# A change to a kernel

A Trainium2 kernel in raw Bass. Each change is traced through the code before it is run; then its result is given, and at the end why.

## The inputs

From the reference program:

~~~python
D_MODEL = 1024
BATCH = 1
SEQ = 512
DEPTH = 2
A_HEAD_DIM = 64
A_Q_HEADS = 8
A_KV_HEADS = 2
WINDOW = 128
ROPE_THETA = 10000.0
B_HEADS = 4
B_HEAD_DIM = 128
B_CONV = 4
B_CHUNK = 64
LRU_WIDTH = D_MODEL
LRU_BLOCKS = 4
LRU_CONV = 4
LRU_C = 8.0
D_FF = 4 * D_MODEL
A_Q_W = A_Q_HEADS * A_HEAD_DIM
A_KV_W = A_KV_HEADS * A_HEAD_DIM
B_W = B_HEADS * B_HEAD_DIM
HYB_SPLITS = (A_Q_W, A_KV_W, A_KV_W, 3 * B_W, B_W, B_HEADS, B_HEADS)
HYB_PROJ = A_Q_W + 2 * A_KV_W + 4 * B_W + 2 * B_HEADS
MIX_W = A_Q_W + B_W
N_HYB = (DEPTH + 1) // 2
N_REC = DEPTH // 2
DN_ALPHA = (2 * DEPTH) ** 0.25
DN_BETA = (8 * DEPTH) ** -0.25
LN_EPS = 1e-5
NORM_EPS = 1e-6
HEAD_DIM = 64
A_GROUPS = ((128, 1), (512, 4), (2048, 16))
A_HEADS_PER_GROUP = 4
A_HEADS = A_HEADS_PER_GROUP * len(A_GROUPS)
A_WIDTH = A_HEADS * HEAD_DIM
B_HEADS_2 = D_MODEL // HEAD_DIM
B_WIDTH = B_HEADS_2 * HEAD_DIM
N_A = DEPTH // 2
N_B = DEPTH - N_A
D_FF_2 = 2816
CONV_W = 3
ROPE_DIM = HEAD_DIM // 4
BLK = 128
def setup_inputs(seed=0):
    out = dict(first_inputs(seed))
    for name, value in second_inputs(seed + 1).items():
        if name != "x":
            out[name + "_2"] = value
    return out
def setup_inputs(seed=0):
    import zlib
    import numpy as np
    out = dict(_drawn_inputs(seed))
    spreads = {}
    factors = {'hyb_sinks': 26.336,
     'hyb_a_log': 3.104,
     'hyb_norm_w': 23.337,
     'rec_b_a': 51.386,
     'rec_b_x': 8.0,
     'conv_b_2': 4.932}
    for name, (base, spread) in spreads.items():
        noise = np.random.default_rng([zlib.crc32(name.encode()), seed]).standard_normal(out[name].shape)
        drawn = base * np.exp(spread * noise) if base else spread * noise
        out[name] = __import__('jax').numpy.asarray(drawn.astype(out[name].dtype))
    for name, factor in factors.items():
        out[name] = (out[name] * factor).astype(out[name].dtype)
    return out
~~~

## The kernel

This version passes the check below. Parts that the changes do not touch are left out, as marked.

~~~python
import numpy as np
import concourse.bass as bass
from concourse import mybir
from contextlib import ExitStack
from itertools import chain
F = mybir.dt.float32
R = mybir.dt.float32r
B16 = mybir.dt.bfloat16
ACT = mybir.ActivationFunctionType
ALU = mybir.AluOpType
AXX = mybir.AxisListType.X
T = 512
# ... lines 13 to 17 left out
    ("rcw", 32), ("rcb", 8), ("rba", 8), ("rbx", 8), ("lam", 8),
    ("bf", 1), ("fcw", 264), ("fcb", 88),
]
VEC_AT = {}
_n = 0
for _name, _k in VEC_SIZES:
    VEC_AT[_name] = _n
    _n += _k
# ... lines 26 to 32 stand in the diff
    for name, k in parts:
        out[name] = (at, k)
        at += k
    return out, at
QKV_ORDER = [0, 1, 12, 13, 2, 9, 14, 15, 10, 11, 16, 17, 3, 4, 5, 6, 7, 8]
HYB_ORDER = [1, 2, 3, 0] + list(range(4, 17)) + [21, 22] + list(range(17, 21))
KVF_ORDER = [0, 1, 2, 3, 4, 11, 12, 5, 6, 13, 14, 7, 8, 15, 16, 9, 10]
PARTS = (8, 8, 6)
# ... lines 41 to 72 left out
    def at(self, key, by=1):
        self.n += by
        self.value[key] = self.n
        return self.sem, by
    def at_all(self, keys):
        self.n += len(keys)
        for key in keys:
# ... lines 80 to 84 left out
    def wait_ge(self, signal, key):
        if self.e is COUNT:
            return
        value = signal.value[key]
        if self.met.get(signal, 0) < value:
            self.met[signal] = value
            self.e.wait_ge(signal.sem, value)
class Count:
    def then_inc(self, sem, by):
        return self
# ... lines 95 to 100 left out
def build_program(nc, D):
    with ExitStack() as ctx:
        def sb(name, shape, dt=F):
            return ctx.enter_context(nc.sbuf_tensor(name, shape, dt))
        signals = []
        def signal(name):
            signals.append(Signal(ctx.enter_context(nc.semaphore("s_" + name))))
# ... lines 108 to 128 left out
        ident, ones, onesd = cst["ident"], cst["ones"], cst["onesd"]
# ... lines 130 to 134 left out
        at0, n0 = places(C0)
        at2, n2 = places(C2)
        def vec(name, i=0, n=1, lo=0, hi=128):
            a = VEC_AT[name] + i
            return VEC[lo:hi, a:a + n]
        def c_of(base, at, name, lo=0, hi=128):
            a, k = at[name]
            return base[lo:hi, a:a + k]
        def c0(name, lo=0, hi=128):
            return c_of(Yf, at0, name, lo, hi)
        def c2(name, lo=0, hi=128):
            return c_of(ARf[:, 18 * T:], at2, name, lo, hi)
# ... lines 147 to 157 left out
        for u, (name, at, kb) in enumerate(PLAN):
# ... lines 159 to 184 left out
        def split_lo(dve, upto):
            for u in range(dve.units, min(upto, len(PLAN))):
                n, s = PLAN[u][2] * 128, u % NW
                dve.wait_ge(w_hi, u)
                if u == GATE_UNIT:
                    gate, cut = gate_cut(s)
                    dve.e.tensor_tensor(cut[:, :, 64:100], gate[:, :, 0:36], f32(cut[:, :, 0:36]), ALU.subtract).then_inc(*w_lo.at(u))
                    continue
                dve.e.tensor_tensor(WL[:, s, 0:n], RAW[:, s, 0:n], f32(WH[:, s, 0:n]), ALU.subtract).then_inc(*w_lo.at(u))
# ... lines 194 to 377 left out
        def rstd_act(act, out, var, scale, eps, own):
            act.e.activation(out, var, ACT.Ln, bias=eps, scale=scale).then_inc(*act_own.at(own))
# ... lines 380 to 393 left out
        def stats_end_dve(dve, n, v):
# ... lines 395 to 397 left out
            dve.e.tensor_tensor(S2[:, h], PS[b][:, h], S1[:, h], ALU.subtract).then_inc(*dve_own.at(("var", n, v)))
# ... lines 399 to 411 left out
        def center_dve(dve, n, i, v):
# ... lines 413 to 416 left out
            dve.e.tensor_tensor(TM[:, 3 + i % 3, h], X[:, i, h], PS[b][:, h], ALU.subtract).then_inc(*ln_c.at((n, i, v)))
        def layer_norm_dve(dve, n, v, between):
            stage, h = LN[n][3], HALF[v]
            for i in range(11):
# ... lines 421 to 423 left out
                if 0 <= m:
                    dve.wait_ge(x_hi, input_key(stage, m, v))
                    dve.wait_ge(x_norm, (n, m, v))
                    if n < 3:
                        dve.e.tensor_tensor(XL[:, m, h], X[:, m, h], f32(XH[:, m, h]), ALU.subtract).then_inc(*x_lo.at(input_key(stage, m, v)))
                    else:
                        dve.e.scalar_tensor_tensor(XL[:, m, h], X[:, m, h], vec("ng", m), f32(XH[:, m, h]),
                                                   ALU.mult, ALU.subtract).then_inc(*x_lo.at(input_key(stage, m, v)))
# ... lines 432 to 439 left out
        def layer_norm_act(act, n, v, between):
            name, l, _, stage = LN[n]
            h = HALF[v]
            for m in range(8):
# ... lines 444 to 446 left out
                if n < 3:
                    input_free(act, stage, v)
                    act.e.activation(XH[:, m, h], t, ACT.Identity, bias=b, scale=g).then_inc(*x_hi.at(input_key(stage, m, v)))
                act.e.activation(X[:, m, h], t, ACT.Identity, bias=b, scale=g).then_inc(*x_norm.at((n, m, v)))
                if n == 3:
                    input_free(act, stage, v)
                    act.wait_ge(x_norm, (n, m, v))
                    act.e.activation(XH[:, m, h], X[:, m, h], ACT.Copy, scale=vec("ng", m)).then_inc(*x_hi.at(input_key(stage, m, v)))
# ... lines 455 to 503 left out
        def rms_add_on_dve(dve, n, v, between):
            h = HALF[v]
            gi, gj, stage = ADD_ON[n]
            def low(i):
                m = i - 2
                if m >= 0:
                    dve.wait_ge(x_hi, input_key(stage, m, v))
                    dve.e.scalar_tensor_tensor(XL[:, m, h], X[:, m, h], vec("ng", gj + m), f32(XH[:, m, h]),
                                               ALU.mult, ALU.subtract).then_inc(*x_lo.at(input_key(stage, m, v)))
                between(i)
            rms_add_dve(dve, n, v, gi, low)
        def rms_add_on_act(act, n, v, between):
            _, gj, stage = ADD_ON[n]
            for m in range(8):
                act.wait_ge(*X_ADDED[n][v][m])
                input_free(act, stage, v)
                act.e.activation(XH[:, m, HALF[v]], X[:, m, HALF[v]], ACT.Copy, scale=vec("ng", gj + m)).then_inc(*x_hi.at(input_key(stage, m, v)))
# ... lines 521 to 620 left out
        def start_pool(pool):
# ... lines 622 to 624 left out
            pool.e.dma_start(CST[:, :], D["small"]).then_inc(*c_cst.at(0, 16))
            pool.e.dma_start(Yf[:, 0:n0], D["c0"]).then_inc(*c_c0.at(0, 16))
# ... lines 627 to 642 left out
        def start_dve(dve):
            dve.e.memset(EPS5, 1e-5)
            dve.e.memset(EPS6, 1e-6).then_inc(*eps_set.at(0))
            def x(m):
                dve.wait_ge(x_hi, ("hyb", m))
                dve.e.tensor_tensor(XL[:, m, :], X[:, m, :], f32(XH[:, m, :]), ALU.subtract).then_inc(*x_lo.at(("hyb", m)))
            def weights(u, i):
                h = HALVES[i]
                dve.wait_ge(w_hi if i else half_hi, u)
                dve.e.tensor_tensor(WL[:, u, h], RAW[:, u, h], f32(WH[:, u, h]), ALU.subtract).then_inc(*(w_lo if i else half_lo).at(u))
# ... lines 653 to 664 left out
        def conv_act(act, key, dst, ps, w, taps, first, u):
            act.wait_ge(unit_done, u)
            act.e.activation(dst, ps, ACT.Identity, bias=first, scale=w(taps - 1)).then_inc(*cv_act.at(key))
# ... lines 668 to 675 left out
        def softplus_act(act, own, out, x, tmp, ready):
# ... lines 677 to 681 left out
            act.e.activation(u, u, ACT.Exp, scale=-1.0).then_inc(*gate_act.at((own, "exp")))
# ... lines 683 to 719 left out
        def rope_act(act, key, u, b, dst, scale, view=lambda bank: bank):
            act.wait_ge(unit_done, u)
            act.e.activation(dst, view(PS[b][:, :]), ACT.Copy, scale=scale).then_inc(*rp_in.at(key))
        def rope_pool(pool, key, dst, cos, turned=rp_rot):
            pool.wait_ge(turned, key)
            pool.e.tensor_tensor(dst, dst, cos, ALU.mult).then_inc(*rp_cos.at(key))
# ... lines 726 to 728 left out
        def rope_dve(dve, key, dst, sin, tmp, turned=rp_rot):
            dve.wait_ge(turned, key)
            dve.e.tensor_tensor(tmp, tmp, sin, ALU.mult).then_inc(*rp_sin.at(key))
# ... lines 732 to 809 left out
        def mlp_dve(dve, l, take):
            w1, w2 = UNIT[f"w1_{l}"], UNIT[f"w2_{l}"]
            for what, q in MLP_PARTS:
                o = 16 * (q % 2)
                for m in range(8):
                    if what == "up":
# ... lines 816 to 820 left out
                        dve.e.tensor_tensor(H[:, o + 8 + m, :], h, f32(H[:, o + m, :]), ALU.subtract).then_inc(*h_lo.at((l, q, m)))
# ... lines 822 to 880 left out
        def ffn_act(act, l, n):
# ... lines 882 to 891 left out
            for what, q in FFN_PARTS:
                if what == "up":
                    for m in range(PARTS[q]):
                        for s in range(2):
# ... lines 896 to 903 left out
                            act.e.activation(pair[s], TM[:, 6 + s, :], ACT.Identity, bias=vec("fcb", 44 * l + blk),
                                             scale=vec("fcw", 132 * l + 3 * blk + 2)).then_inc(*f_a.at((l, q, m, s)))
# ... lines 906 to 921 left out
        def ffn_dve(dve, l, n, take):
# ... lines 923 to 932 left out
            def finish(q, m):
# ... lines 934 to 940 left out
                dve.e.tensor_tensor(H[:, o + 8 + m, :], g, f32(H[:, o + m, :]), ALU.subtract).then_inc(*h_lo.at((l, "f", q, m)))
# ... lines 942 to 1068 left out
        slide = Yf[:, 3328:3456].bitcast(B16)
# ... lines 1070 to 1077 left out
        def turn_sp(sp, r):
# ... lines 1079 to 1083 left out
            for q in range(4):
                mine, other = slice(32 * q, 32 * q + 32), slice(32 * (q ^ 1), 32 * (q ^ 1) + 32)
                sp.e.dma_start(hyb_tmp(r)[mine, :], QKA[r][other, :]).then_inc(*hyb_turn[r % 2].at(("hyb", r) if q == 3 else ("part", r, q), 16))
# ... lines 1087 to 1156 left out
        def hybrid_in_act(act):
# ... lines 1158 to 1171 left out
            for i in range(12):
# ... lines 1173 to 1177 left out
                if i == 3:
                    act.wait_ge(gate_dve, "beta row")
# ... lines 1180 to 1192 left out
            act.e.activation(PICK, c0("sel"), ACT.Copy).then_inc(*act_own.at("pick"))
            act.e.activation(slide, c0("slide"), ACT.Copy).then_inc(*act_own.at("slide"))
            def finish(m):
# ... lines 1196 to 1201 left out
                act.e.activation(rs, rs, ACT.Exp, scale=-0.5).then_inc(*nm_rs.at(m))
# ... lines 1203 to 1241 left out
        def hybrid_in_dve(dve):
# ... lines 1243 to 1256 left out
            for i in range(12):
                split_for(split_lo, dve, us, i + 1, 2)
                if i == 3:
                    dve.wait_ge(ev_act, us[3])
                    dve.e.tensor_tensor(BR[0:4, :], PS[6][0:4, :], GATES[0:4, :], ALU.add).then_inc(*gate_dve.at("beta row"))
                    dve.e.scalar_tensor_tensor(GROW[0], PS[6][32:36, :], vec("dtb", 0, 1, 32, 36), GATES[32:36, :],
                                               ALU.add, ALU.add).then_inc(*gate_dve.at("decay row"))
# ... lines 1264 to 1270 left out
            def pieces(key, out, at, row, rest, piece, ready):
# ... lines 1272 to 1274 left out
                dve.e.tensor_copy(out[p0:p0 + 4, :], row).then_inc(*dve_own.at((key, "piece 0")))
                yield
                dve.wait_ge(dve_own, (key, "piece 0"))
                dve.e.tensor_tensor(rest, row, out[p0:p0 + 4, :], ALU.subtract).then_inc(*dve_own.at((key, "rest 0")))
# ... lines 1279 to 1284 left out
                dve.e.tensor_tensor(rest, rest, piece, ALU.subtract).then_inc(*dve_own.at((key, "rest 1")))
# ... lines 1286 to 1340 left out
        def window_pe(pe):
            def scores(s):
                j, n = WIN[s]
                k0, nk = win_keys(s)
                pe.wait_ge(act_own, "slide")
                pe.wait_ge(rp_out, ("hyb", 1 + j))
                for hp in range(2):
# ... lines 1348 to 1351 left out
                    pe.e.matmul(PS[4 + hp][:, 0:nk], identb, slide[:, 256 - nk:256], start=True, stop=False)
                for hp in range(2):
                    lo = 64 * hp
                    pe.e.matmul(PS[4 + hp][:, 0:nk], QA[j][lo:lo + 64, 128 * n:128 * n + 128], KA[lo:lo + 64, 128 * k0:128 * n + 128],
                                start=False, stop=True).then_inc(*at_s.at((s, hp)))
            def turn(s):
# ... lines 1358 to 1361 left out
                for hp in range(2):
                    pe.wait_ge(at_n, (s, hp))
                    for x in range(win_keys(s)[1] // 128):
                        at = 256 * hp + 128 * x
                        mm = pe.e.transpose(PS[6][:, at:at + 128], win_p(s, hp)[:, 128 * x:128 * x + 128], ident)
                mm.then_inc(*at_t.at(s))
            def out(s):
# ... lines 1369 to 1377 left out
                for x in range(nk // 128):
                    for hp in range(2):
                        lo = 64 * hp
                        mm = pe.e.matmul(PS[7][lo:lo + 64, 128 * n:128 * n + 128], VA[:, 128 * (k0 + x) + lo:128 * (k0 + x) + lo + 64],
# ... lines 1382 to 1391 left out
        def window_dve(dve):
            for i in range(len(WIN) + 3):
                if i == 2:
                    rope_dve(dve, ("hyb", 4), QKA[4], c0("sin"), hyb_tmp(4), hyb_turn[0])
# ... lines 1396 to 1413 left out
                if 0 <= i - 3 and WIN[i - 3][1] == 3:
                    j = WIN[i - 3][0]
                    dve.wait_ge(x_hi, ("hwo", j))
                    dve.e.tensor_tensor(XL[:, j, :], QA[j], f32(XH[:, j, :]), ALU.subtract).then_inc(*x_lo.at(("hwo", j)))
                yield
        def window_act(act):
            for i in range(len(WIN) + 3):
                if 0 <= i - 1 < len(WIN):
                    s = i - 1
                    act.wait_ge(at_r, (s, "1/l"))
                    for hp in range(2):
                        act.e.activation(win_p(s, hp), win_p(s, hp), ACT.Copy, scale=win_cols(s, 4)[:, hp:hp + 1]).then_inc(*at_n.at((s, hp)))
# ... lines 1426 to 1454 left out
        bgcol = COL[:, 64:80].rearrange("p (c h) -> p c h", c=4)
        spare = [sl(24 + i) for i in range(8)] + [TM[:, 5, :], TM[:, 6, :], TM[:, 7, :], Y[:, 7, :]]
        def by4(t):
            return t.rearrange("p (c i) -> p c i", c=4)
        def each(m):
            return m[:, None, :].broadcast_to([128, 4, 128])
        def along(v, h):
            return v[:, :, h:h + 1].broadcast_to([128, 4, 128])
# ... lines 1463 to 1474 stand in the diff
        KB = [sl(22), sl(23), TM[:, 2, :], TM[:, 3, :]]
        def delta_gates_pe(pe, h):
            for key, b, rows in (("g", 4, GP), ("b", 5, BP)):
                claim(pe, b)
                pe.wait_ge(act_own, "pick")
                pe.wait_ge(hyb_pieces, key)
                pe.e.matmul(PS[b][:, :], PICK[:, 128 * h:128 * h + 128], rows, start=True, stop=True).then_inc(*d_pe[h].at(key))
            pe.until[4], pe.until[5] = [(d_act[h], "gl")], [(d_dve[h], "kb")]
        def delta_gates_act(act, h):
            _, _, _, _, _, _, d_, _, f_ = delta_tiles(h)
            gl, kt = COL[:, 80 + 4 * h:84 + 4 * h], COL[:, 100 + 4 * h:104 + 4 * h]
            act.wait_ge(d_dve[h], "d0")
            act.e.activation(f_, PS[4][:, :], ACT.Exp).then_inc(*d_act[h].at("eg"))
# ... lines 1488 to 1491 left out
        def delta_gates_dve(dve, h):
# ... lines 1493 to 1496 left out
            dve.e.tensor_tensor(kt, PS[4][:, 127:T:128], gcol[:, :, h], ALU.subtract)
            dve.e.tensor_tensor(by4(d_), by4(PS[4][:, :]), along(gcol, h), ALU.subtract).then_inc(*d_dve[h].at("d0"))
# ... lines 1499 to 1502 left out
        def delta_gates_pool(pool, h):
            _, _, _, _, _, _, d_, e_, _ = delta_tiles(h)
            pool.wait_ge(d_act[h], "dc")
            pool.e.tensor_tensor(by4(d_), by4(d_), each(c0("mi")), ALU.mult).then_inc(*d_pool[h].at("m1"))
            pool.wait_ge(d_pool[h], "m1")
            pool.e.tensor_tensor(by4(e_), by4(d_), each(c0("ms")), ALU.mult).then_inc(*d_pool[h].at("m2"))
        def delta_pe(pe, h):
            P, Q, K, V, a_, c_, d_, e_, f_ = delta_tiles(h)
            did, dve, act, pool = d_pe[h], d_dve[h], d_act[h], d_pool[h]
            def four(key, a, b):
                for gs in CH:
                    mm = pe.e.matmul(P[:, gs], a[:, gs], b[:, gs], start=True, stop=True)
                mm.then_inc(*did.at(key))
            def turn(key, a):
# ... lines 1517 to 1531 stand in the diff
            pe.wait_ge(dve, "kb")
            pe.wait_ge(dve, "qk")
            four("kk", K, KB[h])
            yield
            pe.wait_ge(dve, "at")
            turn("tk", K)
            yield
# ... lines 1539 to 1563 stand in the diff
            pe.wait_ge(pool, "ka")
            pe.wait_ge(act, "fd")
            pe.wait_ge(dve, ("T", 6))
            four("w", a_, f_)
            yield
            for c, gs in enumerate(CH):
                so, sn, vn = delta_state(a_, c)
                pe.wait_ge(dve, ("oc", c - 1) if c else "nw")
                mm = pe.e.matmul(P[:, 0:128], f_[:, gs], V[:, gs], start=True, stop=c == 0)
                if c:
                    pe.wait_ge(dve, ("S", c - 1))
                    mm = pe.e.matmul(P[:, 0:128], c_[:, gs], so, start=False, stop=True)
# ... lines 1576 to 1578 left out
                if c:
                    pe.e.matmul(P[:, 256:384], so, Q[:, gs], start=True, stop=False)
                mm = pe.e.matmul(P[:, 256:384], vn, d_[:, gs], start=c == 0, stop=True)
                if c < 3:
                    pe.wait_ge(pool, "kl")
                    mm = pe.e.matmul(P[:, 128:256], e_[:, gs], vn, start=True, stop=True)
# ... lines 1585 to 1587 left out
            pe.wait_ge(act, "sq")
            pe.e.matmul(P, ones, a_, start=True, stop=True).then_inc(*did.at("n"))
            pe.until[h] = [(act, "ln")]
            yield
        def delta_act(act, h):
            P, Q, K, V, a_, c_, d_, e_, f_ = delta_tiles(h)
            pe, did, dve, pool = d_pe[h], d_act[h], d_dve[h], d_pool[h]
            yield
# ... lines 1596 to 1611 stand in the diff
            yield
            act.wait_ge(pe, "n")
            act.e.activation(c_, P, ACT.Ln, bias=EPS6, scale=1.0 / 128).then_inc(*did.at("ln"))
            act.wait_ge(did, "ln")
            act.e.activation(c_, c_, ACT.Exp, scale=-0.5).then_inc(*did.at("rs"))
        def delta_dve(dve, h):
            P, Q, K, V, a_, c_, d_, e_, f_ = delta_tiles(h)
            pe, act, did, pool = d_pe[h], d_act[h], d_dve[h], d_pool[h]
            gl = COL[:, 80 + 4 * h:84 + 4 * h]
            dve.wait_ge(pe, "kq")
            dve.wait_ge(pool, "m2")
            dve.e.tensor_tensor(d_, P, d_, ALU.mult).then_inc(*did.at("qk"))
            yield
            dve.wait_ge(pe, "kk")
            dve.e.tensor_tensor(c_, P, e_, ALU.mult).then_inc(*did.at("at"))
            yield
# ... lines 1628 to 1666 stand in the diff
            yield
            for c, gs in enumerate(CH):
                so, sn, vn = delta_state(a_, c)
                dve.wait_ge(pe, ("u", c))
                dve.e.tensor_copy(vn, P[:, 0:128]).then_inc(*did.at(("v", c)))
                yield
                dve.wait_ge(pe, ("o", c))
                if c == 0:
                    dve.e.tensor_copy(sn, P[:, 128:256]).then_inc(*did.at(("S", c)))
                elif c < 3:
                    dve.wait_ge(act, "gl")
                    dve.wait_ge(did, ("S", c - 1))
                    dve.e.scalar_tensor_tensor(sn, so, gl[:, c:c + 1], P[:, 128:256], ALU.mult, ALU.add).then_inc(*did.at(("S", c)))
                dve.e.tensor_copy(Q[:, gs], P[:, 256:384]).then_inc(*did.at(("oc", c)))
# ... lines 1681 to 1685 left out
            dve.e.scalar_tensor_tensor(e_, e_, vec("hnw"), c_, ALU.mult, ALU.mult).then_inc(*did.at("y"))
            dve.wait_ge(did, "y")
            dve.e.tensor_copy(XH[:, 4 + h, :], e_).then_inc(*did.at("hi"))
            dve.wait_ge(did, "hi")
            dve.e.tensor_tensor(XL[:, 4 + h, :], e_, f32(XH[:, 4 + h, :]), ALU.subtract).then_inc(*x_lo.at(("hwo", 4 + h)))
        def delta_pool(pool, h):
            P, Q, K, V, a_, c_, d_, e_, f_ = delta_tiles(h)
            pe, act, dve, did = d_pe[h], d_act[h], d_dve[h], d_pool[h]
            pool.wait_ge(act, "eg")
            pool.wait_ge(pe, "kq")
            pool.e.tensor_tensor(Q, Q, f_, ALU.mult).then_inc(*did.at("qg"))
# ... lines 1697 to 1703 stand in the diff
            for _ in range(11):
                yield
            pool.wait_ge(pe, ("s", 6))
            pool.wait_ge(act, "kc")
            pool.e.tensor_tensor(by4(a_), by4(K), along(bgcol, h), ALU.mult).then_inc(*did.at("ka"))
            pool.wait_ge(act, "kt")
            pool.wait_ge(act, "fd")
            kt = COL[:, 100 + 4 * h:104 + 4 * h]
            pool.e.tensor_tensor(by4(e_), by4(K), kt[:, :, None].broadcast_to([128, 4, 128]), ALU.mult).then_inc(*did.at("kl"))
# ... lines 1713 to 1717 left out
            pool.e.tensor_tensor(e_, Q, Z[h], ALU.mult).then_inc(*did.at("gated"))
# ... lines 1719 to 1747 left out
        def hybrid_mix_pool(pool):
# ... lines 1749 to 1753 left out
            rope_pool(pool, ("hyb", 4), QKA[4], c0("cos"), hyb_turn[0])
# ... lines 1755 to 1762 left out
        def recurrent_pe(pe):
# ... lines 1764 to 1770 left out
            for half in range(2):
                for which in range(2):
                    u = rwg[2 * half + which]
                    pe.wait_ge(w_lo, u)
                    for mo in range(4):
                        m, b = 4 * half + mo, i % 4
                        claim(pe, b)
                        for k in range(2):
                            kk = 2 * (m // 2) + k
                            pe.wait_ge(g_x, kk)
                            mm = three(pe, PS[b][:, :], u, 2 * mo + k, H[:, 16 + kk, :], H[:, 24 + kk, :], k == 0, k == 1)
                        if mo == 3:
# ... lines 1783 to 1790 left out
        def recurrent_act(act):
# ... lines 1792 to 1800 left out
            for half in range(2):
                for which in range(2):
                    u = rwg[2 * half + which]
                    if i:
                        split_hi(act, u + AHEAD)
                    for mo in range(4):
                        m, b = 4 * half + mo, i % 4
# ... lines 1808 to 1810 left out
                        if mo == 3:
# ... lines 1812 to 1820 left out
            def decay(m):
# ... lines 1822 to 1824 left out
                act.e.activation(RB[m], RA[m], ACT.Tanh, scale=P8[:, m:m + 1]).then_inc(*r_t.at(m))
                act.e.activation(RA[m], RA[m], ACT.Exp, scale=NL[:, m:m + 1]).then_inc(*r_a.at(m))
# ... lines 1827 to 1869 left out
        def x_split_dve(dve, m):
            dve.wait_ge(x_hi, ("gate", m))
            dve.e.tensor_tensor(H[:, 24 + m, :], XR[m], f32(H[:, 16 + m, :]), ALU.subtract).then_inc(*g_x.at(m))
        def recurrent_dve(dve):
# ... lines 1874 to 1904 left out
            def low(m):
                dve.wait_ge(x_hi, ("rwo", m))
                dve.e.tensor_tensor(REC_LO[m], XR[m], f32(REC_HI[m]), ALU.subtract).then_inc(*x_lo.at(("rwo", m)))
# ... lines 1908 to 1945 left out
        LG, LEAST, SUM = [sl(i)[0:4, :] for i in (22, 23, 10)], DK[0][0:4, :], DK[1][0:4, :]
# ... lines 1947 to 1996 left out
        def dil_scores_pe(pe, d):
            jb, ns = DIL[d]
            blocks, width = dil_blocks(d)
# ... lines 2000 to 2015 left out
            for i, (n, cols, q, k, k0) in enumerate(blocks):
                for hp in range(2):
                    lo = 64 * hp
# ... lines 2019 to 2147 left out
        def dil_exp_act(act, d):
            blocks, _ = dil_blocks(d)
# ... lines 2150 to 2165 left out
        def dilated_in_act(act):
            us0 = UNIT["qkv"]
            for i, (us, banks, what, jb) in enumerate(QKV_UNITS):
# ... lines 2169 to 2174 left out
                elif what == "v":
# ... lines 2176 to 2184 left out
                    if jb == 3:
# ... lines 2186 to 2193 left out
                        for g in range(3):
                            act.e.activation(WG[g], (c2("cos", 0, 36), c2("sin", 0, 36), DK[5][0:36, :])[g], ACT.Copy, scale=0.0).then_inc(*dl_g.at(("zero", g)))
# ... lines 2196 to 2212 left out
        def dil_max_dve(dve, d):
            jb, ns = DIL[d]
            blocks, width = dil_blocks(d)
# ... lines 2216 to 2223 left out
        def dilated_in_dve(dve):
            us0, sin = UNIT["qkv"], c2("sin")
# ... lines 2226 to 2230 left out
            def rope_sin(i):
# ... lines 2232 to 2234 left out
                dve.e.tensor_tensor(beside4(tmp, jb), beside4(tmp, jb), apart(sin, jb), ALU.mult).then_inc(*rp_sin.at(key))
# ... lines 2236 to 2244 left out
            def first_three():
# ... lines 2246 to 2248 left out
                dve.e.tensor_tensor(sin, sin, RQ, ALU.mult).then_inc(*dve_own.at("sin / rms"))
                dve.wait_ge(dve_own, "sin / rms")
# ... lines 2251 to 2253 left out
                dve.wait_ge(pool_own, "cos / rms")
                dve.e.tensor_tensor(rotated(what, jb), rotated(what, jb), c2("cos"), ALU.mult).then_inc(*rp_cosd.at(("dil", what, jb)))
# ... lines 2256 to 2294 left out
        def dil_shift_dve(dve):
# ... lines 2296 to 2304 left out
            for g in range(3):
                dve.e.tensor_tensor(LG[g].rearrange("p (i r) -> p i r", r=4), least, by_token(PS[4 + g], g),
                                    ALU.subtract).then_inc(*dl_r.at(("shift", g)))
        def dil_sums_dve(dve):
            total = SUM.rearrange("p (i r) -> p i r", r=4)
            part = LEAST.rearrange("p (i r) -> p i r", r=4)
# ... lines 2311 to 2320 left out
        def dil_weights_act(act):
# ... lines 2322 to 2324 left out
            act.e.activation(LEAST, LEAST, ACT.Exp, scale=-1.0).then_inc(*act_own.at("1/sum"))
            for g in range(3):
                act.wait_ge(dl_r, ("weight", g))
                act.wait_ge(dl_g, ("zero", g))
# ... lines 2329 to 2337 left out
        def dil_rest_dve(dve):
            for g in range(3):
                dve.wait_ge(dl_g, ("high", g))
                dve.e.tensor_tensor(WG[g][32:36, :], LG[g], f32(WG[g][0:4, :]), ALU.subtract).then_inc(*dl_low.at(g))
# ... lines 2342 to 2344 left out
        def dilated_in_pool(pool):
            pool.wait_ge(c_c2, 0)
            pool.wait_ge(st_r, ("ln", "x"))
            pool.e.tensor_tensor(c2("cos"), c2("cos"), RQ, ALU.mult).then_inc(*pool_own.at("cos / rms"))
            pool.wait_ge(pool_own, "cos / rms")
# ... lines 2350 to 2352 left out
        def dilated_mix_pe(pe):
            pe.until[4], pe.until[5], pe.until[6] = [[(dl_r, ("sum", g))] for g in range(3)]
            ahead = beside(pe, UNIT["woa"][:3], OUT_BANKS["woa"], XHS[:6], XLS[:6], ready_of("woa", 6))
            for jb in range(6):
# ... lines 2357 to 2364 left out
                for d in [d for d in range(8) if DIL[d][0] == jb]:
                    for n, cols, q, k, k0 in dil_blocks(d)[0]:
                        nb = (cols.stop - cols.start) // 128
                        for x in range(nb):
                            for hp in range(2):
                                lo = 64 * hp
# ... lines 2371 to 2399 left out
        def dilated_mix_dve(dve):
            for jb in range(6):
# ... lines 2402 to 2405 left out
                dve.e.tensor_tensor(XL[:, jb, :], DQ[jb], f32(XH[:, jb, :]), ALU.subtract).then_inc(*x_lo.at(("woa", jb)))
# ... lines 2407 to 2438 left out
        def fox_scores_pe(pe, s):
            jb, n = FOX[s]
            nk = 128 * (n + 1)
            for hp in range(2):
                lo = 64 * hp
# ... lines 2444 to 2455 left out
            for hp in range(2):
                lo = 64 * hp
# ... lines 2458 to 2470 left out
        def fox_out_pe(pe, jb, ns):
# ... lines 2472 to 2477 left out
            for n in ns:
                s = 4 * jb + n
                for x in range(n + 1):
                    for hp in range(2):
                        lo = 64 * hp
# ... lines 2483 to 2624 left out
        def fox_rest_dve(dve, jb):
            dve.wait_ge(x_hi, ("wob", jb))
            dve.e.tensor_tensor(OUT_LO[jb], FQ[jb], f32(OUT_HI[jb]), ALU.subtract).then_inc(*x_lo.at(("wob", jb)))
        def gate_pieces_dve(dve):
# ... lines 2629 to 2633 left out
            for i in range(3):
                dve.e.tensor_copy(PIECE[:, i, :], CR).then_inc(*gate_dve.at(("piece", i)))
                dve.wait_ge(gate_dve, ("piece", i))
                if i < 2:
                    dve.e.tensor_tensor(CR, CR, PIECE[:, i, :], ALU.subtract).then_inc(*gate_dve.at(("rest", i)))
                    dve.wait_ge(gate_dve, ("rest", i))
        def fox_in_dve(dve):
# ... lines 2641 to 2649 left out
            for m in range(8):
# ... lines 2651 to 2654 left out
                dve.e.tensor_tensor(XL[:, m, :], GAINED[m], f32(XH[:, m, :]), ALU.subtract).then_inc(*x_lo.at(("kvf", m)))
# ... lines 2656 to 2877 left out
        block = ctx.enter_context(nc.Block())
        @block.sync
        def _(eng):
            sync_engine(lane(eng))
        @block.tensor
        def _(eng):
            tensor_engine(lane(eng))
        @block.scalar
        def _(eng):
            scalar_engine(lane(eng))
        @block.vector
        def _(eng):
            vector_engine(lane(eng))
        @block.gpsimd
        def _(eng):
            gpsimd_engine(lane(eng))
def shape_constants():
    f = np.float32
    idx = np.arange(128)
    small = np.zeros((4, 128, 128), f)
    small[0] = np.eye(128)
    small[1] = 1.0 / 1024
    small[2] = 1.0
    NEG = -1e30
    small[3] = np.where(idx[None, :] <= idx[:, None], 0, NEG)
    small = small.transpose(1, 0, 2).reshape(128, -1)
    def tables(half, theta):
        inv = (f(theta) ** (-np.arange(half, dtype=f) / f(half))).astype(f)
        ang = (np.arange(T, dtype=f)[:, None] * inv[None, :]).astype(f)
        cos, sin = np.ones((64, T), f), np.zeros((64, T), f)
        for k in range(2 * half):
            cos[k] = np.cos(ang[:, k % half])
            sin[k] = np.sin(ang[:, k % half]) * (-1 if k < half else 1)
        return np.tile(cos, (2, 1)), np.tile(sin, (2, 1))
    q, k = idx[:, None], idx[None, :]
    k2 = np.arange(256)[None, :]
    dist = q + 128 - k2
    slide = np.where((dist >= 0) & (dist < 128), 0, NEG).astype(f)
    dil1 = np.where((dist >= 0) & (dist <= 128), 0, NEG).astype(f)
    dil3 = np.where((k <= q) & ((q - k) % 4 == 0), 0, NEG).astype(f)
# ... lines 2918 to 2929 stand in the diff
    sel2 = np.zeros((128, 2, 128), f)
    for h in range(4):
        sel[h, h, :] = 1
        sel[32 + h, h, :] = 1
        sel[64 + h, h, :] = 1
        for lo in (0, 32):
            sel2[lo + h, h // 2, 64 * (h % 2):64 * (h % 2) + 64] = 1
    cos, sin = tables(32, 10000.0)
    c0 = dict(cos=cos, sin=sin, mi=mi, ms=ms, lv=lv, idc=idc, sel=sel.reshape(128, -1), slide=slide)
    cos, sin = tables(8, 500000.0)
    c2 = dict(cos=cos, sin=sin, dil1=dil1, dil3=dil3, sel2=sel2.reshape(128, -1))
    return small, *(np.ascontiguousarray(np.concatenate([c[n] for n, _ in parts], 1), dtype=f)
                    for c, parts in ((c0, C0), (c2, C2)))
def kernel(**inputs):
# ... lines 2944 to 2947 left out
    I = {k: _np.asarray(v) for k, v in inputs.items()}
    f = _np.float32
    def units(w, kb=8):
        K, N = w.shape
# ... lines 2952 to 2961 left out
    small = _np.zeros((1024, 128), w.dtype)
    small[:, 0:4] = be
    small[:, 32:36] = al
    order = [h for j in range(4) for h in (j, 4 + j)]
    qa = qa.reshape(1024, 8, 64)[:, order].reshape(1024, 512)
    A["hyb"] = units(_np.concatenate([small, qkv, z, qa, ka, va], axis=1))
# ... lines 2968 to 2979 left out
    for w in (I["rec_w_a"][0], I["rec_w_x"][0]):
        a = w.reshape(4, 2, 128, 2, 128).transpose(0, 3, 2, 1, 4).reshape(2, 4, 128, 256)
        g.append(a.transpose(0, 2, 1, 3).reshape(2, 128, 1024))
# ... lines 2983 to 2995 left out
    def at(v, lo):
        out = _np.zeros((128, 1), f)
        out[lo:lo + v.shape[0], 0] = v
        return out
    V = dict(
# ... lines 3001 to 3009 left out
    A["small"], A["c0"], A["c2"] = shape_constants()
# ... lines 3011 to 3019 left out
~~~

## The check

Each version is built for the chip and then run in the instruction-level simulator with its race detector on. The run must end, and the outputs must be finite and agree with the reference within bounds. A version can fail by a data race, a semaphore race, a deadlock, NaN or inf, wrong values, a read of memory that it has not written, or a refusal by the build. The simulator fills memory that was never written with NaN and refuses most reads of bytes that still belong to an earlier tile.

## Change 1, to the kernel above

~~~diff
--- before.py
+++ after.py
@@ -26,7 +26,7 @@
 NVEC = _n
 SMALL = ["ident", "onesd", "ones", "causal"]
 SWAP8 = [i ^ 8 if i < 16 else i for i in range(32)]
-C0 = [("cos", 512), ("sin", 512), ("mi", 128), ("ms", 128), ("lv", 384), ("idc", 64), ("sel", 512), ("slide", 256)]
+C0 = [("cos", 512), ("sin", 512), ("mi", 128), ("ms", 128), ("lv", 160), ("idc", 32), ("sel", 512), ("slide", 256)]
 C2 = [("cos", 512), ("sin", 512), ("dil1", 256), ("dil3", 128), ("sel2", 256)]
 def places(parts):
     at, out = 0, {}
@@ -1463,12 +1463,13 @@
         def delta_tiles(h):
             d_, e_, f_ = spare[3 * h:3 * h + 3]
             return PS[h][:, :], QKV[h], QKV[4 + h], QKV[8 + h], XF[:, 4 + h, :], XF[:, 12 + h, :], d_, e_, f_
-        def blocks(t, half=0):
-            return t[:, 256 * half:256 * half + 256]
-        def by64(t):
-            return t.rearrange("p (c i) -> p c i", c=4)
+        QUARTERS = (0, 32, 64, 96)
+        def small(t, part=0):
+            return t[:, 128 * part:128 * part + 128]
         def level(l):
-            return c0("lv")[:, 64 * l:64 * l + 64][:, None, :].broadcast_to([128, 4, 64])
+            return c0("lv")[:, 32 * l:32 * l + 32][:, None, :].broadcast_to([128, 4, 32])
+        def pairs(t):
+            return by4(t[:, 256:512])
         def delta_state(a_, c):
             return (a_[:, 128 * (c % 2):128 * (c % 2) + 128], a_[:, 128 * ((c + 1) % 2):128 * ((c + 1) % 2) + 128],
                     a_[:, 256 + 128 * (c % 2):384 + 128 * (c % 2)])
@@ -1517,15 +1518,15 @@
                 for gs in CH:
                     mm = pe.e.transpose(P[:, gs], a[:, gs], ident)
                 mm.then_inc(*did.at(key))
-            def halves(key, a, b):
+            def quarters(key, a, b):
                 for c in range(4):
-                    for lo in (0, 64):
-                        mm = pe.e.matmul(P[lo:lo + 64, 64 * c:64 * c + 64], a(c, lo), b(c, lo), start=True, stop=True)
+                    for lo in QUARTERS:
+                        mm = pe.e.matmul(P[lo:lo + 32, 32 * c:32 * c + 32], a(c, lo), b(c, lo), start=True, stop=True)
                 mm.then_inc(*did.at(key))
-            def block(t, half=0):
-                return lambda c, lo: t[lo:lo + 64, 256 * half + 64 * c:256 * half + 64 * c + 64]
+            def block(t, part=0):
+                return lambda c, lo: t[lo:lo + 32, 128 * part + 32 * c:128 * part + 32 * c + 32]
             def decays(c, lo):
-                return c_[lo:lo + 64, 128 * c + lo:128 * c + lo + 64]
+                return c_[lo:lo + 32, 128 * c + lo:128 * c + lo + 32]
             claim(pe, h)
             four("kq", K, Q)
             yield
@@ -1539,25 +1540,41 @@
             pe.wait_ge(act, "kc")
             turn("tv", V)
             yield
-            for lv in range(1, 6):
+            pe.wait_ge(dve, "vb")
+            quarters(("y", 0), decays, lambda c, lo: ident[lo:lo + 32, lo:lo + 32])
+            yield
+            for lv in range(1, 5):
                 pe.wait_ge(dve, ("T", lv - 1))
-                halves(("y", lv), decays, block(e_))
+                quarters(("y", lv), decays, block(e_))
                 yield
                 pe.wait_ge(dve, ("y", lv))
-                halves(("t", lv), block(e_, 1), block(a_))
-                yield
-                if lv == 5:
-                    pe.wait_ge(dve, ("Tt", lv))
-                    halves(("s", lv), block(a_), block(e_, 1))
-                    yield
+                quarters(("t", lv), block(e_, 1), block(a_))
+                yield
+            pe.wait_ge(dve, ("T", 4))
+            for c in range(4):
+                for lo in (0, 64):
+                    mm = pe.e.matmul(P[lo + 32:lo + 64, 32 * c:32 * c + 32], c_[lo:lo + 32, 128 * c + lo + 32:128 * c + lo + 64],
+                                     block(e_)(c, lo), start=True, stop=True)
+            mm.then_inc(*did.at(("y", 5)))
+            yield
+            pe.wait_ge(dve, ("y", 5))
+            for c in range(4):
+                for lo in (0, 64):
+                    pe.e.matmul(P[lo:lo + 32, 128 + 32 * c:160 + 32 * c], block(a_)(c, lo + 32), block(e_, 1)(c, lo + 32), start=True, stop=True)
+                mm = pe.e.matmul(P[32:64, 128 + 32 * c:160 + 32 * c], block(e_, 1)(c, 32), block(a_)(c, 32), start=True, stop=True)
+            mm.then_inc(*did.at(("s", 5)))
+            yield
             pe.wait_ge(dve, ("T", 5))
             for c in range(4):
-                mm = pe.e.matmul(P[64:128, 64 * c:64 * c + 64], c_[0:64, 128 * c + 64:128 * c + 128], block(e_)(c, 0), start=True, stop=True)
+                mm = pe.e.matmul(P[64:128, 256 + 64 * c:320 + 64 * c], c_[0:64, 128 * c + 64:128 * c + 128], pairs(e_)[0:64, c, :],
+                                 start=True, stop=True)
             mm.then_inc(*did.at(("y", 6)))
             yield
+            pe.wait_ge(act, "fd")
             pe.wait_ge(dve, ("y", 6))
             for c in range(4):
-                mm = pe.e.matmul(P[0:64, 64 * c:64 * c + 64], block(a_)(c, 64), block(e_, 1)(c, 64), start=True, stop=True)
+                mm = pe.e.matmul(P[0:64, 64 * c:64 * c + 64], a_[64:128, 64 * c:64 * c + 64], f_[64:128, 128 * c + 64:128 * c + 128],
+                                 start=True, stop=True)
             mm.then_inc(*did.at(("s", 6)))
             yield
             pe.wait_ge(pool, "qg")
@@ -1596,16 +1613,18 @@
             yield
             act.wait_ge(pe, "tk")
             act.e.activation(K, P, ACT.Copy).then_inc(*did.at("kc"))
-            yield
-            yield
             for _ in range(11):
                 yield
-            act.wait_ge(dve, ("T", 5))
+            act.wait_ge(dve, ("T", 4))
             act.wait_ge(pool, "zero")
+            for lo in QUARTERS:
+                act.e.activation(by4(f_[lo:lo + 32, :])[:, :, lo:lo + 32], by4(small(e_, 1)[lo:lo + 32, :]), ACT.Copy)
+            yield
+            act.wait_ge(pe, ("s", 5))
             for lo in (0, 64):
-                fd = act.e.activation(by4(f_[lo:lo + 64, :])[:, :, lo:lo + 64], by64(blocks(e_, 1)[lo:lo + 64, :]), ACT.Copy)
+                fd = act.e.activation(by4(f_[lo:lo + 32, :])[:, :, lo + 32:lo + 64], by4(P[lo:lo + 32, 128:256]), ACT.Copy, scale=-1.0)
             fd.then_inc(*did.at("fd"))
-            for _ in range(2 + 1 + 8):
+            for _ in range(1 + 2 + 1 + 8):
                 yield
             act.wait_ge(dve, ("oc", 3))
             act.e.activation(a_, Q, ACT.Square).then_inc(*did.at("sq"))
@@ -1628,39 +1647,40 @@
             yield
             dve.wait_ge(pe, "tv")
             dve.e.tensor_tensor(by4(V), by4(P), along(bcol, h), ALU.mult).then_inc(*did.at("vb"))
-            dve.wait_ge(did, "at")
-            for lo in (0, 64):
-                mo = dve.e.tensor_tensor(by64(blocks(a_, 1)[lo:lo + 64, :]), by4(c_[lo:lo + 64, :])[:, :, lo:lo + 64],
-                                         level(0)[lo:lo + 64], ALU.mult)
-            mo.then_inc(*did.at("pairs"))
-            dve.wait_ge(did, "pairs")
-            dve.e.tensor_tensor(by64(blocks(e_, 1)), c0("idc")[:, None, :].broadcast_to([128, 4, 64]), by64(blocks(a_, 1)),
-                                ALU.subtract).then_inc(*did.at("T0"))
-            dve.wait_ge(did, "T0")
-            dve.e.transpose(blocks(e_), blocks(e_, 1)).then_inc(*did.at(("T", 0)))
-            yield
-            for lv in range(1, 6):
+            yield
+            dve.wait_ge(pe, ("y", 0))
+            dve.e.tensor_tensor(by4(small(a_)), by4(small(P)), level(0), ALU.mult).then_inc(*did.at(("y", 0)))
+            dve.wait_ge(did, ("y", 0))
+            dve.e.tensor_tensor(by4(small(e_)), c0("idc")[:, None, :].broadcast_to([128, 4, 32]), by4(small(a_)),
+                                ALU.subtract).then_inc(*did.at(("Tt", 0)))
+            dve.wait_ge(did, ("Tt", 0))
+            dve.e.transpose(small(e_, 1), small(e_)).then_inc(*did.at(("T", 0)))
+            yield
+            for lv in range(1, 5):
                 dve.wait_ge(pe, ("y", lv))
-                dve.e.tensor_tensor(by64(blocks(a_)), by64(P[:, 0:256]), level(lv), ALU.mult).then_inc(*did.at(("y", lv)))
+                dve.e.tensor_tensor(by4(small(a_)), by4(small(P)), level(lv), ALU.mult).then_inc(*did.at(("y", lv)))
                 yield
                 dve.wait_ge(pe, ("t", lv))
                 dve.wait_ge(did, ("T", lv - 1))
-                dve.e.tensor_tensor(blocks(e_), blocks(e_), P[:, 0:256], ALU.subtract).then_inc(*did.at(("Tt", lv)))
-                if lv < 5:
-                    dve.wait_ge(did, ("Tt", lv))
-                    dve.e.transpose(blocks(e_, 1), blocks(e_)).then_inc(*did.at(("T", lv)))
-                    yield
-                    continue
-                yield
-                dve.wait_ge(pe, ("s", lv))
-                dve.e.tensor_tensor(blocks(e_, 1), blocks(e_, 1), P[:, 0:256], ALU.subtract).then_inc(*did.at(("T", lv)))
-                yield
+                dve.e.tensor_tensor(small(e_), small(e_), small(P), ALU.subtract).then_inc(*did.at(("Tt", lv)))
+                dve.wait_ge(did, ("Tt", lv))
+                dve.e.transpose(small(e_, 1), small(e_)).then_inc(*did.at(("T", lv)))
+                yield
+            dve.wait_ge(pool, "zero")
+            for lo in (0, 32):
+                dve.e.tensor_copy(pairs(e_)[lo:lo + 32, :, lo:lo + 32], by4(small(e_))[lo:lo + 32])
+            dve.wait_ge(pe, ("y", 5))
+            dve.e.tensor_copy(small(a_), small(P)).then_inc(*did.at(("y", 5)))
+            yield
+            dve.wait_ge(pe, ("s", 5))
+            dve.e.tensor_scalar(pairs(e_)[32:64, :, 0:32], by4(small(P, 1))[32:64], -1.0, None, ALU.mult).then_inc(*did.at(("T", 5)))
+            yield
             dve.wait_ge(pe, ("y", 6))
-            dve.e.tensor_copy(a_[64:128, 0:256], P[64:128, 0:256]).then_inc(*did.at(("y", 6)))
+            dve.e.tensor_copy(a_[64:128, 0:256], P[64:128, 256:512]).then_inc(*did.at(("y", 6)))
             yield
             dve.wait_ge(pe, ("s", 6))
-            dve.wait_ge(pool, "zero")
-            dve.e.tensor_scalar(by4(f_[0:64, :])[:, :, 64:128], by64(P[0:64, 0:256]), -1.0, None, ALU.mult).then_inc(*did.at(("T", 6)))
+            dve.wait_ge(act, "fd")
+            dve.e.tensor_scalar(by4(f_[0:64, :])[:, :, 64:128], by4(P[0:64, 0:256]), -1.0, None, ALU.mult).then_inc(*did.at(("T", 6)))
             yield
             dve.wait_ge(pe, "w")
             dve.e.tensor_scalar(c_, P, -1.0, None, ALU.mult).then_inc(*did.at("nw"))
@@ -1697,7 +1717,9 @@
             yield
             yield
             pool.wait_ge(did, "qg")
-            pool.e.memset(f_, 0.0).then_inc(*did.at("zero"))
+            pool.e.memset(f_, 0.0)
+            pool.wait_ge(dve, "at")
+            pool.e.memset(e_[0:32, 256:512], 0.0).then_inc(*did.at("zero"))
             yield
             yield
             yield
@@ -2918,12 +2940,11 @@
     j, i = q, k
     mi = (i >= j).astype(f)
     ms = (i > j).astype(f)
-    row, col = idx[:, None] % 64, np.arange(64)[None, :]
+    row, col = idx[:, None] % 32, np.arange(32)[None, :]
     lv = []
-    for l in range(6):
-        j, i = (row, col) if l == 0 else (col, row)
+    for l in range(5):
         b = 1 << l
-        lv.append(((i // (2 * b) == j // (2 * b)) & (i // b % 2 == 1) & (j // b % 2 == 0)).astype(f))
+        lv.append(((row // (2 * b) == col // (2 * b)) & (row // b % 2 == 1) & (col // b % 2 == 0)).astype(f))
     lv = np.concatenate(lv, 1)
     idc = (row == col).astype(f)
     sel = np.zeros((128, 4, 128), f)
~~~

### Trace

1. The diff, hunk by hunk.
- C0: `lv` goes from 384 to 160 columns and `idc` from 64 to 32; later offsets and n0 shift in `Yf`.
- Helpers: `small` (128 columns), 32-wide `level`, `pairs` (columns 256:512 as [4, 64]).
- `delta_pe` helpers: `quarters` writes `P[lo:lo+32, 32c:32c+32]` for lo = 0, 32, 64, 96.
- `delta_pe` body: new ("y", 0), levels 1 to 4, new ("y", 5), ("s", 5), moved ("y", 6), ("s", 6); all in bank `PS[h]`.
- `delta_act`: four copies from `e_` into `f_`, then two reads of `P[lo:lo+32, 128:256]`, key "fd".
- `delta_dve`: new levels, copies into `pairs(e_)`, a read of `small(P, 1)[32:64]`.
- `delta_pool`: a second memset on `e_[0:32, 256:512]`, "zero" moved onto it.
- `shape_constants`: five 32-wide masks.

2. Constants. `lv` is 5 × 32 = 160 and `idc` is 32, as in C0. n0 falls from 2496 to 2240, and `slide` stays at 3328. `level(4)` ends at column 160.

3. Rounds, counted by `yield`. PE: kq 1, kk 2, tk 3, tv 4, y0 5, levels 6 to 13, y5 14, s5 15, y6 16, s6 17, w 18.
- DVE: qk 1, at 2, vb 4, T0 5, levels 6 to 13, y5 14, T5 15, y6 16, T6 17.
- ACT: kc 3, eleven yields, copies at 14, "fd" at 15. Then 1+2+1+8 = 12 yields cover rounds 15 to 26; PE's chunk loop fills 19 to 26.
- Pool: "ka" waits ("s", 6) at 17 and PE's w at 18 waits "ka".
- No wait points at a later round of the same head. The interleaving driver is left out.

4. Are the matmul operands legal? In `quarters`, `decays(c, lo)` and `block(e_)` both start at partition lo, and the output starts at lo. The Trainium skill, "TensorE: Matmul & The Clock Gate", names 0/32/64/96 as tile positions, taken from the operands' start partitions. The y5 matmuls use rows lo and output partitions lo+32: tiles (0,32), (64,96). The s5 matmuls use tiles (32,0), (96,64), (32,32). All are on that grid. Whether the Bass builder accepts start partition 96 is not in the printed lines.

5. Do row tiles collide in bank h? `quarters` issues row tiles 0, 32, 64, 96 back to back into one bank, each into its own quadrant. The Trainium skill, "PSUM — Partial Sum Buffer", quotes the vendor that different row tiles may not access one bank together; its measured failure is for one bank × quadrant. So the sequence is tested per quadrant.
- y0, y, t: quadrant q is written only by row tile q.
- s5, c = 0: quadrant 0 from row 32, quadrant 2 from row 96, quadrant 1 from row 32; the same for c = 3.
- y5 quadrant 1 comes from row 0, s5 quadrant 1 from row 32, with `pe.wait_ge(dve, ("y", 5))` between.
- y6: quadrants 2, 3 from rows 0:64 after ("T", 5). s6 follows ("y", 6).
No quadrant sees two row tiles without a wait. The per-bank reading stays a risk.

6. Round 14 in PSUM. y5 writes only partitions 32:64 and 96:128 of columns 0:128. `tensor_copy(small(a_), small(P))` reads all 128 partitions. Partitions 0:32 and 64:96 hold the finite t4 result, since `start=True` clears bits and not data. s5 reads `a_` only at partitions 32:64 and 96:128.

7. Round 15: two engines read bank h after ("s", 5). ACT reads `P[0:32, 128:256]` and `P[64:96, 128:256]`, quadrants 0 and 2. DVE reads `small(P, 1)[32:64]`, quadrant 1. Nothing orders them, but the quadrants differ, which the PSUM page allows.

8. Round 16: does y6 race ACT's reads? The lines are `pe.wait_ge(dve, ("T", 5))`, then `matmul(P[64:128, 256 + 64 * c:320 + 64 * c], ...)`. That writes quadrants 2 and 3 of bank h, columns 256:512.
- ACT's second read, lo = 64, covers quadrant 2, columns 128:256, and carries "fd".
- `pe.wait_ge(act, "fd")` stands after the y6 matmuls and the `yield`, before s6.
- Is there a path through DVE? ("T", 5) is raised after `dve.wait_ge(pe, ("s", 5))` only. `dve.wait_ge(act, "fd")` comes in round 17.
- So both ACT's read and PE's write depend only on ("s", 5): ACT runs two activations, while DVE runs one `tensor_scalar` before PE starts.
- The columns are disjoint, but the PSUM page states that a different address in the same bank × quadrant still collides.
- By this head's own waits, DVE's following read `P[64:128, 256:512]` after ("y", 6) is also unordered against "fd", in the same quadrant 2.
This is an unordered PE write against an ACT read in bank h, quadrant 2, first for h = 0.

9. Remaining SBUF writers and readers.
- `memset(e_[0:32, 256:512])` waits "at", the last DVE read of old `e_`; levels touch only columns 0:256.
- `pairs(e_)[0:64]`: DVE writes [0:32, :, 0:32], [32:64, :, 32:64] and [32:64, :, 0:32]; the memset supplies [0:32, :, 32:64]. All four blocks are written. ("T", 5) sits on the last DVE instruction, in a FIFO queue.
- `memset(f_, 0.0)` carries no increment; "zero" sits on the next Pool instruction. Each Q7 core runs in order on its own partitions, and the second memset completes only when all eight cores are done, so "zero" covers both memsets ahead of ACT's round 14 copies.
- `small(a_)` at y0: `tensor_tensor` after ("y", 0). The copy `a_[64:128, 0:256]` follows ("y", 6), after s5's reads in matmul order.
- s6 reads `f_[64:128, 128c+64:128c+128]` after "fd".
- `kl` overwrites `e_` after ("s", 6), behind y6's read.
- The `idc` minus `small(a_)` op has both SBUF inputs starting at partition 0.

10. Values. y0 gives AT per 32-block, masked row odd, column even: lower triangular L. Tt0 = I − L and T is its 32×32 transpose. Each level forms y = mask(AT·Tt) and Tt −= Tt·y. y5 = L21·Tt11. The s5 pair gives yT·T22, the transpose of Tt22·y, negated into the upper block of `f_`. The third matmul gives Tt22·y, negated into the lower block of `pairs`. Level 6 repeats this at 64. The algebra agrees with a block inverse.

11. Weighing. No count, shape or value fault was found. A build refusal at partition 96 would come first, but no printed line shows one and the skill lists 96 as a position. The missing order in step 8 exists on every schedule: y6's write to quadrant 2 of `PS[h]` has no path from "fd". The per-bank row-tile risk falls in the same class. The forecast is a PSUM bank conflict, with a pass possible only if the detector compares bytes alone.

Verdict before the run: it fails with a data race (chance of passing: 27 in 100).

### Result

The version failed with a data race.

~~~text
PsumBankConflict: PSUM bank conflict (core 0): PE WRITE(ps0) and the earlier Activation READ(ps0) both use PSUM bank 0, partitions 64-95, and nothing orders them: the earlier instruction is Activation instruction #233 and engine PE is only synchronized with Activation instructions through #223.
Prior Instruction I-15191 : ACT Activation out=[dt.float32@AR_set+1061984:[[16384, 32], [128, 4], [1, 32]]] in=[dt.float32@ps0_set+32896:[[512, 32], [1, 128]], 0, -1, 0] func=ActivationFunctionType.Copy  update:S[s_d_act0]++1
Current Instruction I-2534 :  PE Matmult wait:S[s_d_dve0]>=23 out=[dt.float32@ps0_set+33024:[[512, 64], [1, 64]]] in=[dt.float32@AR_set+13056:[[16384, 64], [1, 64]], dt.float32@XF_set+6208:[[8192, 64], [1, 64]]] start_tensor_calc=True stop_tensor_calc=True tile_size=(64, 64) tile_position=(0, 64) 
~~~

## Trying a fix

Step 8 found this fault. The PE write to `ps0` (wait `s_d_dve0` >= 23, 64x64 tile at (0, 64)) is y6; Activation #233 is the lo = 64 read that carries "fd". Partitions 64-95 are quadrant 2, and PE is synchronized only through #223.

~~~diff
--- before.py
+++ after.py
@@ -1566,4 +1566,5 @@
             yield
             pe.wait_ge(dve, ("T", 5))
+            pe.wait_ge(act, "fd")
             for c in range(4):
                 mm = pe.e.matmul(P[64:128, 256 + 64 * c:320 + 64 * c], c_[0:64, 128 * c + 64:128 * c + 128], pairs(e_)[0:64, c, :],
@@ -1571,5 +1572,4 @@
             mm.then_inc(*did.at(("y", 6)))
             yield
-            pe.wait_ge(act, "fd")
             pe.wait_ge(dve, ("y", 6))
             for c in range(4):
~~~

The moved wait puts both ACT reads before y6, and so before DVE's read that follows ("y", 6); s6 keeps the order through PE's queue. A cycle is unlikely: "fd" needs ("s", 5), ("T", 4) and "zero", all from earlier rounds, though the driver is left out. No count changes. Later heads and accuracy remain as risks that the first stop may have hidden; a pass is the likelier result. Chance of passing: 84 in 100.

The patched version passed the check.

The run confirms the moved wait: no bank conflict is left in `ps0`, and no deadlock, count or value fault shows; the patched version was not run on a chip. It is a real order and cures the fault. "fd" sits on the lo = 64 read itself, and the overlap of y6 with ACT's two reads is given up.

## Why change 1 failed

The rule: two engines in one bank × quadrant need an order even at disjoint columns. The Trainium skill, "PSUM — Partial Sum Buffer", states it. A chip would be harmed when the two overlap: that page reports `PSUM_COLLISION` and wrong data for the reader (not run on a chip). Before the change, ACT's copies into `f_` read `e_` in SBUF, not PSUM, so they needed no order against these matmuls.

The trace in hindsight. The forecast was right. Step 8 decided it, naming the pair, quadrant 2 and head 0. Its second pair, DVE's read after ("y", 6), is closed by the same wait on "fd". The patched version keeps `quarters`, so step 4's doubt on partition 96 is settled for the build. It also keeps step 5's row tiles in one bank; the checker accepts them, which settles nothing for the chip. Step 3 rested on the left-out interleaving driver.

To carry over. When a change gives a second engine a read of a PSUM bank that later matmuls write, list each access by bank × quadrant, not by column. Check that the first of those matmuls into that quadrant, not only a later one, is ordered after the read, as here by a wait on the read's own increment.
